# Two-stage transformer block stack with split-precision F32R matmuls

A Trainium2 kernel in Tile, and a series of changes to it. Each change is traced through the code, then its result is given.

The kernel runs two two-layer blocks over feature-major activations, first layers with Fourier, retention and gated products and then layers with pooling, attention and a feed-forward part. `Stream` fetches weights in units of eight 128 by 128 blocks: a sync DMA fills `raw`, ScalarE copies it to the F32R tile `hi`, and a subtraction leaves the remainder in `lo`, so that `mm3` adds three products per block in PSUM. `Ahead` scales chunks of `x` before the norm is known, multiplies them, and applies the row factors and the shift in `finish`. Temporary tiles come from `tt`, where each tag has the slot count that `cur["bufs"]` gives it. Data dependencies between accesses order the engines, while `follow`, `in_order` and `add_manual_dep` add scheduling edges where the code wants a fixed order on one engine.

## The inputs

The reference program's inputs, by name, type and shape:

~~~text
x: float32 [1, 256, 1024]
c: float32 [1, 1024]
norm1_g: float32 [2, 1024]
norm2_g: float32 [2, 1024]
ada_w: float32 [2, 1024, 6144]
ada_b: float32 [2, 6144]
w_in: float32 [2, 1024, 7168]
w_fourier: float32 [2, 1024, 1024]
w_ret: float32 [2, 1024, 1024]
w_out: float32 [2, 1024, 1024]
ffn_up: float32 [2, 1024, 5632]
conv_w: float32 [2, 3, 5632]
conv_b: float32 [2, 5632]
ffn_down: float32 [2, 2816, 1024]
final_g: float32 [1024]
c_2: float32 [1, 1024]
ctx_2: float32 [1, 256, 1024]
c_ctx_2: float32 [1024]
norm1_g_2: float32 [2, 1024]
norm2_g_2: float32 [2, 1024]
w_mod_2: float32 [2, 1024, 6144]
b_mod_2: float32 [2, 6144]
w_in_2: float32 [2, 1024, 5376]
w_pool_2: float32 [2, 4, 64, 64]
pool_scale_2: float32 [2, 256]
sgu_w_2: float32 [2, 4, 128, 128]
sgu_b_2: float32 [2, 4, 128]
na_rpb_2: float32 [2, 8, 15, 31]
w_pool_out_2: float32 [2, 256, 1024]
w_sgu_out_2: float32 [2, 256, 1024]
w_attn_out_2: float32 [2, 512, 1024]
w_o_2: float32 [2, 1024, 1024]
w_ff1_2: float32 [2, 1024, 4096]
w_ff2_2: float32 [2, 4096, 1024]
final_g_2: float32 [1024]
~~~

## The kernel

This version passes the check below. Parts that the changes do not touch are left out, as marked.

~~~python
from contextlib import ExitStack, contextmanager
import numpy as np
import concourse.bass as bass
import concourse.tile as tile
from concourse import mybir
from concourse.masks import make_identity
F32 = mybir.dt.float32
F32R = mybir.dt.float32r
AF = mybir.ActivationFunctionType
ALU = mybir.AluOpType
AX = mybir.AxisListType
D = 1024
T = 256
KT = D // 128
DFF1 = 2816
M1 = DFF1 // 128
DFF2 = 4096
NH = 8
EPS = 1e-6
NEG = -1e30
BLOCK = 128 * 128
_p, _k = np.arange(128)[:, None], np.arange(KT)[None, :]
RES = 512 * (_k // 4) + 128 * (_p // 32) + 32 * (_k % 4) + _p % 32
N_BLOCKS = (2 * (D * 7 * D + 3 * D * D + D * 2 * DFF1 + DFF1 * D)
            + D * 512 + 2 * (D * 5376 + D * D + D * D + 2 * D * DFF2)) // BLOCK
N_UNITS = N_BLOCKS // 8
ENDS = (2336 // 8, 3336 // 8, N_UNITS)
COLS = {}
# ... lines 29 to 33 left out
N_COLS = _n
ET = mybir.EngineType
PE, ACT, DVE = ET.PE, ET.Activation, ET.DVE
RATES1 = ((0.33, 0.45, 0.5, 0, 0.2, 0.75), (0.55, 0.55, 0.55, 0, 0.42, 0.9))
RATES2 = dict(pooling=0.1, attention=0.25, merge=1.7, out=1.2, ffn=1.9)
STEPS = (0.8, 0.5)
LOW_POOL, SQ_POOL = (1, 3, 5, 7), (3, 4, 5, 6)
class Stream:
    def __init__(self, nc, ws):
        self.nc, self.ws = nc, ws
        self.n = 0
        self.req = []
        self.units = {}
        self.ahead = 0
        self.later = []
        self.steps = []
        self.per_unit = self.credit = 1
    def pools(self, raws, ws, first=0):
        self.raws, self.wps = raws, ws
        self.u0 = -(-self.n // 8) + first
        self.apart = 0
    def _load(self, u, parts=None, raw=None):
        traced = self.nc.cur_bb.bb.instructions
        if parts is None:
            i = max(0, u - self.u0 - self.apart)
            raw = self.raws[i % len(self.raws)].tile([128, 1024], F32, name="wraw")
            wp = self.wps[i % len(self.wps)]
            hi = wp.tile([128, 1024], F32R, name="whi")
            lo = wp.tile([128, 1024], F32R, name="wlo")
        else:
            self.apart += 1
            hi, lo = parts[:, 0], parts[:, 1]
        self.nc.sync.dma_start(raw, self.ws[u])
        self.dma = traced[-1]
        self.nc.scalar.copy(hi, raw)
        self.cast = traced[-1]
        self.units[u] = hi, lo
        if parts is None:
            def low():
                self.nc.vector.tensor_sub(lo, raw, hi.bitcast(F32))
                self.sub = traced[-1]
        else:
            def low():
                self.nc.vector.tensor_sub(lo, raw, hi.bitcast(F32))
        return low
    def fetch(self):
        u = self.unit + 1
        while u in self.units:
            u += 1
        assert u not in ENDS
        return self._load(u)
    def _unit(self):
        u = self.unit = self.n // 8
        if u not in self.units:
            self._load(u)()
        self.hi, self.lo = self.units.pop(u)
        for v in range(u + 1, u + 1 + self.ahead):
            if v in ENDS:
                break
            if v not in self.units:
                self._load(v)()
        self.on_unit(u)
        due = [f for d, f in self.later if d <= u]
        self.later = [x for x in self.later if x[0] > u]
# ... lines 98 to 100 left out
        if self.steps and self.credit >= 1:
            self.credit -= 1
            self.steps.pop(0)()
    def defer(self, units, f):
        self.later.append((self.n // 8 + units, f))
    def flush(self):
# ... lines 107 to 121 left out
def build(ctx, tc, a, out):
    nc = tc.nc
    PS = bass.MemoryType.PSUM
    def pool(name, bufs=1, space=None, c=ctx):
        kw = {} if space is None else {"space": space}
        return c.enter_context(tc.tile_pool(name=name, bufs=bufs, reuse_waits="tile", **kw))
# ... lines 128 to 140 left out
    def tt(tag, name, shape, dt=F32):
        tag = cur["alias"].get(tag, tag)
        return cur["tp"].tile(list(shape), dt, name=name, tag=tag, bufs=cur["bufs"][tag])
    def gtile(shape, name):
        return gp.tile(list(shape), F32R, name=name, tag="g")
    @contextmanager
    def in_order(*engines):
        traced = nc.cur_bb.bb.instructions
        n = len(traced)
        yield
        last = {}
        for i in traced[n:]:
            if i.engine in engines:
                if i.engine in last:
                    tc.add_manual_dep(i, last[i.engine].name, mybir.DependencyInfo(mybir.DependencyClass.NoSync, mybir.DependencyReason.DATA),
                                      reason="in_order")
                last[i.engine] = i
    def mm3(o, lh, ll, rh, rl, start, stop):
        nc.tensor.matmul(o, lh, rh, start=start, stop=False)
        nc.tensor.matmul(o, lh, rl, start=False, stop=False)
        nc.tensor.matmul(o, ll, rh, start=False, stop=stop)
    def split(src, hi, lo):
        nc.scalar.copy(hi, src)
        nc.vector.tensor_sub(lo, src, hi.bitcast(F32))
    def late_split(src, hi, lo):
        def late():
            nc.scalar.copy(hi, src)
            follow(st.cast)
            nc.vector.tensor_sub(lo, src, hi.bitcast(F32))
            follow(st.sub)
        st.defer(1, late)
    def tiles(v):
        return [v[:, k, :] for k in range(v.shape[1])]
    ck = gl.tile([128, KT], F32, name="ck")
    nc.sync.dma_start(ck, a["ck"])
    cs = gl.tile([128, KT, 32], F32, name="cs")
    nc.gpsimd.memset(cs, 0.0)
    csil = gl.tile([128, KT], F32, name="csil")
    nc.scalar.activation(csil, ck, AF.Tanh, scale=0.5)
    nc.vector.scalar_tensor_tensor(out=csil, in0=csil, scalar=1.0, in1=ck, op0=ALU.add, op1=ALU.mult)
    nc.vector.tensor_scalar(out=cs[:, :, 0], in0=csil, scalar1=0.5, scalar2=None, op0=ALU.mult)
    cvec = {}
    junk = gl.tile([128, D], F32, name="junk")
    def silu(v):
        c, t = cvp.tile([128, D], F32, name="cvec"), modp.tile([128, D], F32, name="mraw")
        nc.sync.dma_start(c, a["cvec"][v])
        nc.scalar.activation(t, c, AF.Tanh, scale=0.5)
        nc.vector.tensor_scalar(out=c, in0=c, scalar1=0.5, scalar2=None, op0=ALU.mult)
        nc.vector.scalar_tensor_tensor(out=c, in0=t, scalar=1.0, in1=c, op0=ALU.add, op1=ALU.mult)
        cvec[v] = c
    ident = gl.tile([128, 128], F32, name="ident")
    make_identity(nc, ident)
    ones = gl.tile([128, 1], F32, name="ones")
    nc.vector.memset(ones, 1.0)
    mhalf = gl.tile([128, 2], F32, name="mhalf")
    nc.vector.memset(mhalf, -0.5)
    epsc = gl.tile([128, 1], F32, name="epsc")
    nc.vector.memset(epsc, EPS)
    cols = [gl.tile([128, COLS["conv_w"]], F32, name="colsa"), gl.tile([128, N_COLS - COLS["conv_w"]], F32, name="colsb")]
    def col(name, i, n=1):
        o = COLS[name] + i
        late = o >= COLS["conv_w"]
        o -= COLS["conv_w"] if late else 0
        return cols[late][:, o:o + n]
    mods = {}
    for b in range(2):
        for l in range(2):
            for p in range(6):
                mods[b, l, p] = gl.tile([128, 2 if b else 1, KT], F32, name=f"mod{b}{l}{p}")
    traced = nc.cur_bb.bb.instructions
    def follow(prev):
        tc.add_manual_dep(traced[-1], prev.name, mybir.DependencyInfo(mybir.DependencyClass.NoSync, mybir.DependencyReason.DATA), reason="pace")
    def gemv_wide(raw):
        ps = ps_at.tile([128, 512], F32, name="at")
# ... lines 215 to 220 left out
    def columns_wide(k, part):
        c = ps_at.tile([128, 512], F32, name="at")
# ... lines 223 to 226 left out
    def gemv(b, l, p, k):
        if l is None:
            return [lambda: None, lambda: silu(k)]
        raw = modp.tile([128, D], F32, name="mraw")
# ... lines 231 to 250 left out
    def on_unit(u):
        advance()
        pace["credit"] = min(pace["credit"] + pace["rate"], 3)
        while todo and pace["credit"] >= 1 + (todo[0][0] == 1):
            key = todo.pop(0)
            pace["credit"] -= 1 + (key[0] == 1)
            steps = gemv(*key)
            steps.pop(0)()
            if steps:
                flying.append((key, steps))
    st.on_unit = on_unit
    def need(b, l, p):
        while any(key[:3] == (b, l, p) for key in todo):
            key = todo.pop(0)
            flying.append((key, gemv(*key)))
        while any(key[:3] == (b, l, p) for key, _ in flying):
            advance()
        return mods[b, l, p]
    def fm(reqs, rhs, fresh=False, at=None):
        p = ps_mm.tile([128, 512], F32, name="mm")
        n = rhs[0][0].shape[-1]
        late = []
        for i, (r, (xh, xl)) in enumerate(zip(reqs, rhs)):
            wh, wl = st.take(*r) if isinstance(r[0], str) else r
            if at and i in at:
                at[i]()
            if fresh:
                nc.tensor.matmul(p[:, :n], wh, xh, start=(i == 0), stop=False)
                nc.tensor.matmul(p[:, :n], wl, xh, start=False, stop=False)
                late.append((wh, xl))
            else:
                mm3(p[:, :n], wh, wl, xh, xl, i == 0, i == len(reqs) - 1)
        for i, (wh, xl) in enumerate(late):
            nc.tensor.matmul(p[:, :n], wh, xl, start=False, stop=(i == len(late) - 1))
        return p[:, :n]
    def two(reqs, rhs, put, then=(None, None), fresh=False):
        ws = [[st.take(*r) for r in q] for q in reqs]
        for s, f in zip((slice(0, 256), slice(256, 512)), then):
# ... lines 289 to 293 left out
    def tm(name, l, c0, h, tts, fresh=False):
        ps = [ps_mm.tile([128, 2, 256], F32, name="mm") for _ in range(len(tts) // 2)]
        late = []
        for k in range(KT):
            wh, wl = st.take(name, l, 128 * k, c0, 2)
            for j, t in enumerate(tts):
                o = ps[j // 2][:, j % 2, :]
                xh, xl = h(k, slice(t * 128, t * 128 + 128))
                last = k == KT - 1 and j % 2 == 1
                nc.tensor.matmul(o, xh, wh, start=(k == 0 and j % 2 == 0), stop=False)
                if fresh:
                    late.append((o, xl, wh, last))
                else:
                    nc.tensor.matmul(o, xl, wh, start=False, stop=False)
                nc.tensor.matmul(o, xh, wl, start=False, stop=last and not fresh)
        for o, xl, wh, last in late:
            nc.tensor.matmul(o, xl, wh, start=False, stop=last)
        return ps
    def tms(name, l, c0, h, pre, fms):
        ps = [ps_mm.tile([128, 2, 256], F32, name="mm") for _ in range(4)]
        pf = [ps_s.tile([128, 2, 256], F32, name="sc") for _ in fms]
        ws, wf = {}, {}
        def lows(c, k):
            for t in range(2):
                nc.tensor.matmul(ps[c][:, t, :], h(k, slice(t * 128, t * 128 + 128))[1], ws[c, k][0], start=False, stop=(k == KT - 1 and t == 1))
        def lows_fm(i, k):
            for j in range(2):
                nc.tensor.matmul(pf[i][:, j, :], wf[i, j, k][0], h(k, slice(0, 256))[1], start=False, stop=(k == KT - 1 and j == 1))
        def take(k, parts=(0, 1)):
            for c in range(4 if 0 in parts else 0):
                ws[c, k] = st.take(name, l, 128 * k, c0 + 256 * c, 2)
            for i, f in enumerate(fms if 1 in parts else ()):
                for j in range(2):
                    wf[i, j, k] = st.take(name, l, 128 * k, f + 128 * j)
        pre(-1, -1, take)
        for c in range(4):
            for t in range(2):
                nc.tensor.matmul(ps[c][:, t, :], h(0, slice(t * 128, t * 128 + 128))[0], ws[c, 0][0], start=(t == 0), stop=False)
        for k in range(KT):
            for c in range(4):
                pre(k, c, take)
                wh, wl = ws[c, k]
                for t in range(2):
                    xh = h(k, slice(t * 128, t * 128 + 128))[0]
                    if k:
                        nc.tensor.matmul(ps[c][:, t, :], xh, wh, start=False, stop=False)
                    nc.tensor.matmul(ps[c][:, t, :], xh, wl, start=False, stop=False)
                lows(c, k)
            for i in range(len(fms)):
                pre(k, 4 + i, take)
                for j in range(2):
                    wh, wl = wf[i, j, k]
                    xh = h(k, slice(0, 256))[0]
                    nc.tensor.matmul(pf[i][:, j, :], wh, xh, start=(k == 0 and j == 0), stop=False)
                    nc.tensor.matmul(pf[i][:, j, :], wl, xh, start=False, stop=False)
                lows_fm(i, k)
        return ps, pf
    def sq_sums(xs, scale=None, tag="sq", meanwhile=None, run=True):
        acc = tt(tag, "acc", (128, 256))
        parts = [acc]
        for k, x in enumerate(xs):
            sq = acc if k == 0 else tt(tag, "sq", (128, 256))
            kw = {} if scale is None else dict(scale=scale[:, k:k + 1])
            if k == KT - 1 and scale is None:
                nc.vector.tensor_mul(sq, x, x)
            else:
                nc.scalar.activation(sq, x, AF.Square, **kw)
            if 0 < k < KT - 1:
                (nc.gpsimd if k in SQ_POOL else nc.vector).tensor_tensor(out=acc, in0=acc, in1=sq, op=ALU.add)
            elif k:
                parts.append(sq)
        if meanwhile:
            meanwhile()
        sums = lambda: token_sums(parts)
        return sums() if run else sums
    def token_sums(parts):
        ps = ps_s.tile([128, 512], F32, name="sc")
        for i, p in enumerate(parts):
            for t in range(2):
                nc.tensor.matmul(ps[:, t:t + 1], p[:, 128 * t:128 * t + 128], ones[:, 0:1],
                                 start=(i == 0 and t == 0), stop=(i == len(parts) - 1 and t == 1))
        return ps[:, 0:2]
    def rsqrt_cols(v):
        m = smp.tile([128, 2], F32, name="rs_v")
        r = smp.tile([128, 2], F32, name="rs_r")
        nc.scalar.activation(m, v, AF.Identity, scale=1.0 / D, bias=epsc)
        nc.gpsimd.tensor_tensor(out=r, in0=m, in1=mhalf, op=ALU.pow)
        return r
    def to_rows(r):
        bc = ps_at.tile([128, 512], F32, name="at")
        for t in range(2):
            nc.tensor.matmul(bc[:, 128 * t:128 * t + 128], r[:, t:t + 1].broadcast_to((128, 128)), ident, start=True, stop=True)
        return bc[:, 0:256]
    def gain(sc, g):
        A = smp.tile([128, KT], F32, name="nA")
        nc.vector.scalar_tensor_tensor(out=A, in0=sc, scalar=1.0, in1=g, op0=ALU.add, op1=ALU.mult)
        return A
    def modulation(xs, A, bc, sh, dst):
        tags = cur["nus"]
        lag = min(len(tags), KT) - 1
# ... lines 394 to 409 left out
    def norm_mod(xs, g, sc, sh, dst):
        A = gain(sc, g)
        return modulation(xs, A, to_rows(rsqrt_cols(sq_sums(xs))), sh, dst)
    class Ahead:
        def __init__(self, tags, xs, A, n=1, squares=False):
            self.A, self.xs = A, xs
            self.parts = [] if squares else None
            self.y = [v[:, i] for v in [tt(t, "y", (128, n, 2, 258), F32R) for t in tags] for i in range(n)]
            self.n = 0
        def upto(self, n):
            for k in range(self.n, n):
                if self.parts is not None:
                    self.square(k)
                hi, lo, A = self.y[k][:, 0, 0:256], self.y[k][:, 1, 0:256], self.A[:, k:k + 1]
                nc.scalar.activation(hi, self.xs[k], AF.Copy, scale=A)
                nc.vector.scalar_tensor_tensor(out=lo, in0=self.xs[k], scalar=A, in1=hi.bitcast(F32), op0=ALU.mult, op1=ALU.subtract)
            self.n = n
        def square(self, k):
            sq = tt("sq", "sq" if k else "acc", (128, 256))
            if k == KT - 1:
                nc.vector.tensor_mul(sq, self.xs[k], self.xs[k])
            else:
                nc.scalar.activation(sq, self.xs[k], AF.Square)
            if 0 < k < KT - 1:
                nc.vector.tensor_add(self.parts[0], self.parts[0], sq)
            else:
                self.parts.append(sq)
        def shift(self, sh):
            self.sh = sh
            for k, y in enumerate(self.y):
                v = sh[:, k:k + 1].broadcast_to((128, 2))
                nc.gpsimd.tensor_copy(y[:, 0, 256:258], v)
                nc.gpsimd.tensor_tensor(out=y[:, 1, 256:258], in0=v, in1=y[:, 0, 256:258].bitcast(F32), op=ALU.subtract)
        def product(self, req, at=None):
            return fm(req, [(y[:, 0, :], y[:, 1, :]) for y in self.y], at=at)
        def run(self, reqs, dst, to=None):
            if self.parts is None:
                sums = sq_sums(self.xs, run=False)
                box = []
                ats = [{4: lambda: box.append(sums())}, {1: lambda: self.rows(box[0])}, {}]
                ps = [self.product(r, at) for r, at in zip(reqs, ats)]
                steps = self.steps(dst)
                run(steps[:1])
                out = [self.finish(ps[0])]
                run(steps[1:])
                return out + [self.finish(p) for p in ps[1:]]
            box = []
            def factors():
                box.append(rsqrt_cols(token_sums(self.parts)))
                st.fetch()()
            ps = [self.product(reqs[0], {3: factors}), self.product(reqs[1], {1: lambda: self.rows(box[0], True)})]
            near = st.unit + 2 not in st.units
            low = [st.fetch()]
            steps = self.steps(dst)
            run(steps[:2])
            to = to or [None] * len(reqs)
            out = [self.finish(ps[0], to[0])]
            run(steps[2:4])
            if near:
                low.pop()()
            run(steps[4:KT - 1])
            for r in reqs[2:]:
                if near:
                    low.append(st.fetch())
                ps.append(self.product(r))
            run(steps[KT - 1:KT])
            out.append(self.finish(ps[1], to[1]))
            run(steps[KT:KT + 2])
            if near:
                low.pop(0)()
            run(steps[KT + 2:])
            run(low)
            return out + [self.finish(p, t) for p, t in zip(ps[2:], to[2:])]
        def rows(self, r, factors=False):
            self.bc = tt("ro", "bc", (128, 256))
            nc.scalar.copy(self.bc, to_rows(r if factors else rsqrt_cols(r)))
        def steps(self, dst):
            return modulation(self.xs, self.A, self.bc, self.sh, dst)
        def finish(self, p, to=None, func=AF.Identity, scale=1.0):
            s = smp.tile([128, 1], F32, name="shw")
            nc.vector.tensor_scalar(out=s, in0=p[:, 256:257], scalar1=scale, scalar2=None, op0=ALU.mult)
            t = tt("r", "t", (128, 256))
            nc.vector.tensor_mul(t, p[:, 0:256], self.bc)
            to = t if to is None else to
            nc.scalar.activation(to, t, func, bias=s, scale=scale)
            return to
    def run(steps):
        for f in steps:
            f()
    def half(src):
        h = smp.tile([128, KT], F32, name="ghalf")
        nc.vector.tensor_scalar(out=h, in0=src, scalar1=0.5, scalar2=None, op0=ALU.mult)
        return h
    def rstd_col(var, mul=1.0):
        v = smp.tile([128, 1], F32, name="rc_v")
        r = smp.tile([128, 1], F32, name="rc_r")
# ... lines 506 to 508 left out
    x = xp.tile([128, KT, T], F32, name="x")
    hq = [None, None]
    hcol = lambda k, s: (hq[k // 4][0][:, k % 4, s], hq[k // 4][1][:, k % 4, s])
    with ExitStack() as c1:
# ... lines 513 to 515 left out
        cur.update(tp=pool("t1", 1, c=c1), bufs=dict(
            A=2, B=2, C=1, kv=2, vh=2, vl=2, qh=2, ql=2, sg=2, dm=1, sm=1, yn=1, r=4, ro=2, gt=4, go=2, nu=3), alias=dict(sq="r", sqb="gt"), nus=["nu"] * 3 + ["go"] * 2 + ["gt"] * 3)
# ... lines 518 to 521 left out
        def startup(dst):
            A = smp.tile([128, KT], F32, name="nA")
# ... lines 524 to 526 left out
            def load(k):
                raw = tt(wide[k][0], "mraw8", (128, KT, 256)) if k < 7 else gp.tile([128, KT, 256], F32, name="mraw8", tag="g")
# ... lines 529 to 543 left out
            def sums():
                ps = ps_s.tile([128, 512], F32, name="sc")
# ... lines 546 to 587 left out
        rope = k1.tile([128, 2, 256], F32, name="rope1")
# ... lines 589 to 591 left out
        def load_constants(dep):
            after(rope[:, 0, 0:1], dep)
            nc.scalar.dma_start(rope, a["rope1"])
            for nm, w in (("dft1a", 256), ("dft1b", 256), ("dft2", 256)):
                raw = tt("vh", "dftraw", (128, 512))
                after(raw[:, 0:1], dep)
                nc.scalar.dma_start(raw[:, :w], a[nm])
                dh = k1.tile([128, w], F32R, name=nm + "h")
                dl = k1.tile([128, w], F32R, name=nm + "l")
                split(raw[:, :w], dh, dl)
                dft[nm] = (dh, dl)
        cos, sin = rope[:, 0, :], rope[:, 1, :]
        def aside():
            return [v[:, j] for v in [tt(t, "ah", (128, 2, 256)) for t in ("dm", "sm")] for j in range(2)]
        def ahead1(b, l, p, g):
            return Ahead(["qh", "qh", "ql", "ql", "vh", "vh", "vl", "vl"], tiles(x), gain(need(b, l, p)[:, 0, :], col(g, 8 * l, 8)), squares=True)
        for l in range(2):
            hh, hl = gtile(S8, "hh"), gtile(S8, "hl")
            dst = lambda k: (hh[:, k, :], hl[:, k, :])
            if l == 0:
                pre = startup(dst)
            rhs = [(hh[:, k, :], hl[:, k, :]) for k in range(KT)]
            hk = lambda k, s: (hh[:, k, s], hl[:, k, s])
            win = lambda c0: [("w_in", l, 128 * k, c0) for k in range(KT)]
            def rotary(c0, dst, ps=None):
                p1, p2 = ps or (fm(win(c0), rhs), fm(win(c0 + 128), rhs))
                for j, (ca, cb, op) in enumerate(((cos, sin, ALU.subtract), (sin, cos, ALU.add))):
                    ta = tt("r", "ra", (128, 256))
                    tb = tt("r", "rb", (128, 256))
                    nc.vector.tensor_mul(ta, p1, ca)
                    nc.vector.tensor_mul(tb, p2, cb)
                    o = tt("ro", "ro", (128, 256))
                    nc.vector.tensor_tensor(out=o, in0=ta, in1=tb, op=op)
                    hi, lo = dst(j)
                    split(o, hi, lo)
            if l:
                pace["rate"] = 0
                y.shift(need(0, l, 0)[:, 0, :])
                first = y.run([win(c + 128 * j) for c in (2 * D, D) for j in range(2)], dst, aside())
                pinned.close()
                kv0 = tt("kv", "kv", (128, 4, 2, 256), F32R)
                rotary(None, lambda j: (kv0[:, 0, j, :], kv0[:, 1, j, :]), first[:2])
            pace["rate"] = 0
            Uh, Ul = tt("A", "Uh", (128, 2, D), F32R), tt("A", "Ul", (128, 2, D), F32R)
            yfh, yfl = tt("B", "yfh", S8, F32R), tt("B", "yfl", S8, F32R)
            def fourier(g):
                gs = slice(128 * g, 128 * g + 128)
                v = ps_s.tile([128, 512], F32, name="sc")
# ... lines 640 to 645 left out
                def second():
                    y = ps_at.tile([128, 512], F32, name="at")
# ... lines 648 to 659 left out
            def gate_tanh(p):
                th = tt("gt", "gt", (128, 256))
                nc.scalar.activation(th, p, AF.Tanh, scale=0.5)
                return th
            us, ths = [], []
            if l == 0:
                with in_order(PE, ACT, DVE):
                    us, lg = tms("w_in", l, 0, hk, pre, (5 * D, 5 * D + 256))
                st.ahead = 1
            for c in range(4):
                p = us[c] if us else tm("w_in", l, 256 * c, hk, (0, 1), fresh=c == 0)[0]
                if c == 0:
                    pace["rate"] = RATES1[l][0]
                    if l == 0:
                        load_constants(mods[0, 0, 0][:, 0, 7:8])
# ... lines 675 to 680 left out
            def gated(c0, nm, lead, rr, put, ths=()):
                ths = list(ths)
                def logits(m):
                    ths.append(gate_tanh(fm(win(c0 + 128 * m), rhs)))
                for m in range(len(ths), lead):
                    logits(m)
                for m in range(KT):
                    pb = fm([(nm, l, 128 * k, 128 * m) for k in range(KT)], rr)
                    put(m, ths[m], pb)
                    if m + lead < KT:
                        logits(m + lead)
            pace["rate"] = RATES1[l][1]
            yr = {}
            def retention(h, kv, qh, ql, box):
# ... lines 695 to 697 left out
                sps = ps_s.tile([128, 512], F32, name="sc")
# ... lines 699 to 707 left out
                def second():
                    y = ps_at.tile([128, 2, 256], F32, name="at")
# ... lines 710 to 714 left out
                    for it in range(2):
                        bs = smp.tile([128, 6], F32, name="bs")
                        mv = smp.tile([128, 2], F32, name="mv")
# ... lines 718 to 720 left out
                        nm = smp.tile([128, 1], F32, name="nmr")
# ... lines 722 to 724 left out
                    def third():
                        tps = ps_at.tile([128, 2, 256], F32, name="at")
# ... lines 727 to 760 left out
            def put(m, th, pb):
                o = tt("go", "go", (128, 256))
                nc.vector.scalar_tensor_tensor(out=o, in0=th, scalar=1.0, in1=pb, op0=ALU.add, op1=ALU.mult)
                nc.vector.tensor_add(o, o, gf[:, m, :])
                split(o, mh[:, m, :], ml[:, m, :])
            def early_unit(i, tag):
                newest = st.cast
                low = st._load((2336 * l // 2 + 640) // 8 + i, tt(tag, "wx", (128, 2, 1024), F32R), modp.tile([128, D], F32, name="mraw"))
                follow(newest)
                def late():
                    newest = st.sub
                    neg = len(traced)
                    low()
                    tc.add_manual_dep(traced[neg], newest.name, mybir.DependencyInfo(mybir.DependencyClass.NoSync, mybir.DependencyReason.DATA), reason="pace")
                st.defer(1, late)
            gated(6 * D, "w_ret", 4, [(yr["h"][:, k, :], yr["l"][:, k, :]) for k in range(KT)], put)
            g1 = half(need(0, l, 2)[:, 0, :])
            y = ahead1(0, l, 4, "norm2_g")
            h2, l2 = gtile(S8, "hh"), gtile(S8, "hl")
            y.shift(need(0, l, 3)[:, 0, :])
            up = lambda i: [("ffn_up", l, 128 * k, 128 * i) for k in range(KT)]
            pace["rate"] = RATES1[l][3]
            def residual_out(m):
                p = fm([("w_out", l, 128 * k, 128 * m) for k in range(KT)], [(mh[:, k, :], ml[:, k, :]) for k in range(KT)])
                nc.vector.scalar_tensor_tensor(out=x[:, m, :], in0=p, scalar=g1[:, m:m + 1], in1=x[:, m, :], op0=ALU.mult, op1=ALU.add)
                y.upto(m + 1)
            for m in range(KT - 1):
                residual_out(m)
                if m in (0, 2, 4):
                    early_unit(m // 2, "C" if m == 4 else "kv")
            st.fetch()()
            pace["rate"] = 0
            with in_order(PE, ACT, DVE):
                residual_out(KT - 1)
                first = y.run([up(0), up(M1), up(1)], lambda k: (h2[:, k, :], l2[:, k, :]), aside())
            rhs2 = [(h2[:, k, :], l2[:, k, :]) for k in range(KT)]
            hid = []
            st.ahead = 2
            for m in range(M1):
                pace["rate"] = RATES1[l][4] if m > 2 else 0
                z = []
                for ab in range(2):
                    i = ab * M1 + m
                    p = first.pop(0) if first else fm(up(i), rhs2, fresh=m == 1)
                    w = lambda t: col("conv_w", (l * 3 + t) * 44 + i)
                    zz = tt("r", "z", (128, 256))
# ... lines 807 to 812 left out
                if m % 8 == 0:
                    tg = ("A", "kv", "B")[m // 8]
                    fh, fl = tt(tg, "fh", S8, F32R), tt(tg, "fl", S8, F32R)
                o = tt("go", "gb", (128, 256))
                nc.vector.tensor_mul(o, ga, z[1])
                (late_split if m < M1 - 1 else split)(o, fh[:, m % 8, :], fl[:, m % 8, :])
                hid.append((fh[:, m % 8, :], fl[:, m % 8, :]))
            st.ahead = 1
            g2 = need(0, l, 5)[:, 0, :]
            if l == 1:
                hq = [(gtile((128, 4, 512), "hh"), gtile((128, 4, 512), "hl")) for _ in range(2)]
# ... lines 824 to 828 left out
                def context_mod(rows):
                    sc, sh = need(1, 0, 1)[:, 1, :], need(1, 0, 0)[:, 1, :]
                    run(modulation(tiles(cx), gain(sc, col("norm1_g_2", 0, 8)), rows, sh, lambda k: hcol(k, slice(256, 512))))
                st.defer(13, context_sums)
            for m in range(KT):
                pace["rate"] = RATES1[l][5] if m < (7 if l else 6) else 0
                if l == 0 and m == 5:
                    y = ahead1(0, 1, 1, "norm1_g")
                if l == 0 and m == KT - 1:
                    st.fetch()()
                    pinned = ExitStack()
                    pinned.enter_context(in_order(PE, ACT, DVE))
                p = fm([("ffn_down", l, 128 * k, 128 * m) for k in range(M1)], hid)
                nc.vector.scalar_tensor_tensor(out=x[:, m, :], in0=p, scalar=g2[:, m:m + 1], in1=x[:, m, :], op0=ALU.mult, op1=ALU.add)
                if l == 0 and m >= 5:
                    y.upto(m + 1)
            st.flush()
        closing = sq_sums(tiles(x)), sq_sums(tiles(x), col("final_g", 0, 8), "sqb")
# ... lines 847 to 850 left out
    for l in range(2):
        with ExitStack() as c2:
            both = l == 0
            N = 512 if both else 256
# ... lines 855 to 861 left out
            st.per_unit = STEPS[l]
            k2 = pool(f"k2{l}", c=c2)
            cur.update(tp=pool(f"t2{l}", 1, c=c2), bufs=dict(
                po=1, so=1, ao=2, vv=2, kk=2, qq=2, pt=2, P=3, bias=2, gt=2 if both else 4, go=2, r=4, ro=2, nu=5), alias=dict(sq="r", vn="P"), nus=["nu"] * 5)
            rope = k2.tile([128, 2, 256], F32, name="rope2")
            nc.scalar.dma_start(rope, a["rope2"])
            cos, sin = rope[:, 0, :], rope[:, 1, :]
            icnt = k2.tile([128, 2, 256], F32, name="icnt")
# ... lines 870 to 872 left out
            swh = k2.tile([128, 512], F32R, name="swh")
            swl = k2.tile([128, 512], F32R, name="swl")
# ... lines 875 to 877 left out
            wph = k2.tile([128, 256], F32R, name="wph")
            wpl = k2.tile([128, 256], F32R, name="wpl")
            split(wpr, wph, wpl)
            sgb = k2.tile([128, 2, 128], F32, name="sgb")
            nc.scalar.dma_start(sgb, a["sgu_b"][l])
            def values(hf, tts, vv=None):
                vv = tt("vv", "vv", (128, 4, 4, 2, 64), F32R) if vv is None else vv
                for i, p in zip(tts[::2], tm("w_in_2", l, 1792 + 256 * hf, hcol, tts)):
                    split(p.rearrange("p t (h d) -> p t h d", d=64), vv[:, i:i + 2, :, 0, :], vv[:, i:i + 2, :, 1, :])
                return vv
            if both:
# ... lines 889 to 891 left out
                A = gain(sc[:, 0, :], g)
                Af = smp.tile([128, KT], F32, name="nA")
# ... lines 894 to 896 left out
                v2 = smp.tile([128, 2], F32, name="rs_w")
# ... lines 898 to 904 left out
                run(modulation(tiles(x), Af, row2, sh[:, 0, :], lambda k: hcol(k, slice(0, 256))))
                def close(k0):
                    for k in range(k0, k0 + 4):
                        nc.vector.scalar_tensor_tensor(out=x[:, k, :], in0=x[:, k, :], scalar=fg[:, k:k + 1], in1=row1, op0=ALU.mult, op1=ALU.mult)
# ... lines 909 to 920 left out
            def pool_out(j, pdr):
                pp = ps_at.tile([128, 512], F32, name="at")
# ... lines 923 to 954 left out
            def sgu(t, vnh, vnl):
                mx = ps_s.tile([128, 2, 256], F32, name="sc")
# ... lines 957 to 966 left out
            for t, p in enumerate([v[:, i, :] for v in tm("w_in_2", l, 512, hcol, range(nt)) for i in range(2)]):
                bs = smp.tile([128, 6], F32, name="bs")
                mv = smp.tile([128, 2], F32, name="mv")
# ... lines 970 to 978 left out
            def roped(p):
# ... lines 980 to 986 left out
                return o
            def scaled_split(src, hi, lo):
                nc.scalar.activation(hi, src, AF.Copy, scale=0.125)
                nc.vector.scalar_tensor_tensor(out=lo, in0=src, scalar=0.125, in1=hi.bitcast(F32), op0=ALU.mult, op1=ALU.subtract)
            def soft(P, s, negm):
                sums = smp.tile([128, 1], F32, name="sums")
                nc.scalar.activation(P, s, AF.Exp, bias=negm, accum_out=sums)
                r = smp.tile([128, 1], F32, name="rsum")
# ... lines 995 to 1001 left out
            def attend(j, vv, kk, qq):
# ... lines 1003 to 1009 left out
                def lat(qt):
                    if j == 0 and qt == 0:
                        load_bias(0)
                    s = box["s"] = [ps_s.tile([128, 512], F32, name="sc") for _ in range(2)]
                    scores(s, slice(128 * qt, 128 * qt + 128), slice(0, 512))
                def lat_soft(qt):
                    for e, s in enumerate(box.pop("s")):
                        m1 = smp.tile([128, 1], F32, name="m1")
                        m2 = smp.tile([128, 1], F32, name="m2")
                        nm = smp.tile([128, 1], F32, name="nm")
# ... lines 1020 to 1023 left out
                        P = box[qt, e] = tt("P", "P", (128, 512))
# ... lines 1025 to 1027 left out
                def lat_t(qt):
                    qs = slice(128 * qt, 128 * qt + 128)
                    for e in range(2):
                        if qt == 0:
                            box["pt", e] = tt("pt", "pt", (128, 2, 4, 256), F32R)
                        t = ps_at.tile([128, 4, 128], F32, name="at")
# ... lines 1034 to 1036 left out
                def pv(pts, kts, cols_):
                    o = ps_at.tile([128, 2, 256], F32, name="at")
# ... lines 1039 to 1049 left out
                def con():
                    s = box["c"] = [ps_s.tile([128, 2, 256], F32, name="sc") for _ in range(2)]
                    for qt in range(2):
                        scores([v[:, qt, :] for v in s], slice(256 + 128 * qt, 384 + 128 * qt), slice(256, 512))
                def con_soft():
                    for e, s in enumerate(box.pop("c")):
                        mx = smp.tile([128, 2], F32, name="mx")
                        nc.vector.reduce_max(mx, s, axis=AX.X)
                        nc.vector.tensor_scalar(out=mx, in0=mx, scalar1=-1.0, scalar2=None, op0=ALU.mult)
                        P = box["P", e] = tt("P", "P", (128, 2, 256))
                        for qt in range(2):
                            soft(P[:, qt, :], s[:, qt, :], mx[:, qt:qt + 1])
                def con_t():
                    pc = box["pc"] = tt("pt", "pt", (128, 2, 2, 2, 256), F32R)
                    for e in range(2):
                        t = ps_at.tile([128, 2, 256], F32, name="at")
# ... lines 1066 to 1138 left out
            mrhs = [(mq[k // 4][0][:, k % 4, :], mq[k // 4][1][:, k % 4, :]) for k in range(KT)]
            def add_to(dst, p, g):
                nc.vector.scalar_tensor_tensor(out=dst, in0=p, scalar=g, in1=dst, op0=ALU.mult, op1=ALU.add)
            def residual(p, m, g):
                add_to(x[:, m, :], p[:, 0:256], g[0][:, m:m + 1])
                if both:
                    add_to(hc[m], p[:, 256:512], g[1][:, m:m + 1])
            def products(reqs, rr, g, y=None, dst=None):
                left = []
                for m in range(6 if both else KT):
                    pace["rate"] = RATES2["out"] if m < 6 else 0
                    residual(fm(reqs(m), rr), m, g)
                    if y:
                        y.upto(m + 1)
                if both:
                    pace["rate"] = 0
                    def put(i, s, p):
                        add_to((hc if s.start else tiles(x))[6 + i], p, g[s.start > 0][:, 6 + i:7 + i])
                        if not s.start:
                            y.upto(7 + i)
                        elif i == 0:
                            y.rows(left.pop())
                            left.extend(y.steps(dst))
                            run(left[:8])
                    for sums in two([reqs(6), reqs(7)], rr, put, (lambda: sq_sums(tiles(x)), None)):
                        left.append(sums)
                return left[8:]
            def context_norm(g, sc, sh, dst, ahead, mid):
                sums = sq_sums(hc, run=False)
                box = []
                ps = [ahead[0]({4: lambda: box.append(sums())})]
                rows = to_rows(rsqrt_cols(box[0]))
                steps = modulation(hc, gain(sc[:, 1, :], g), rows, sh[:, 1, :], lambda k: dst(k, slice(256, 512)))
                run(steps)
                ps.append(ahead[1]())
                run(mid)
                return ps + [f() for f in ahead[2:]]
            fq = [(gtile((128, 4, N), "hh"), gtile((128, 4, N), "hl")) for _ in range(2)]
            fcol = lambda k, s: (fq[k // 4][0][:, k % 4, s], fq[k // 4][1][:, k % 4, s])
            sc, sh = need(1, l, 4), need(1, l, 3)
            g = col("norm2_g_2", 8 * l, 8)
            lat = slice(0, 256)
            wo = lambda m: [("w_o_2", l, 128 * k, 128 * m) for k in range(KT)]
            A = gain(sc[:, 0, :], g)
            y = Ahead(["ao"] * 2, tiles(x), A, 4) if both else Ahead(["kk"] * 4 + ["qq"] * 2 + ["bias"] * 2, tiles(x), A)
            y.shift(sh[:, 0, :])
            left = products(wo, mrhs, (g1l, g1c) if both else (g1l,), y, lambda k: fcol(k, lat))
            rhs2 = [fcol(k, slice(0, N)) for k in range(KT)]
            per = 2048 // N
            bufs = ("vv", "vv", "ao", "ao", "po", "so", "pt", "pt") if both else ("vv", "vv", "pt", "pt")
            nb = 0
            ff1 = lambda m: [("w_ff1_2", l, 128 * k, 128 * m) for k in range(KT)]
            pace["rate"] = 0
            if both:
                ws = [[st.take(*r) for r in ff1(m)] for m in range(2)]
                first = context_norm(g, sc, sh, fcol, [lambda at=None, w=w: y.product(w, at) for w in ws], left)
                first = [y.finish(p) for p in first]
            else:
                first = y.run([ff1(m) for m in range(3)], lambda k: fcol(k, lat))
            def square(p, d):
                rl = tt("P", "rl", (128, p.shape[-1]))
                nc.vector.tensor_scalar(out=rl, in0=p, scalar1=0.0, scalar2=None, op0=ALU.max)
                r2 = tt("bias", "r2", (128, p.shape[-1]))
                nc.scalar.activation(r2, rl, AF.Square)
                split(r2, *d)
            for q in range(4):
# ... lines 1205 to 1225 left out
                else:
                    if both:
                        hq = [(gtile((128, 4, 512), "hh"), gtile((128, 4, 512), "hl")) for _ in range(2)]
                        g, sc, sh = col("norm1_g_2", 8, 8), need(1, 1, 1), need(1, 1, 0)
                        y = Ahead(["ao"] * 2, tiles(x), gain(sc[:, 0, :], g), 4)
                        y.shift(sh[:, 0, :])
                        left = products(ff2, hid, [g2[:, v, :] for v in range(2)], y, lambda k: hcol(k, lat))
                        ps = context_norm(g, sc, sh, hcol, [lambda at=None, r=gate_w(1, i, m): y.product(r, at) for m, i in ((0, 0), (0, 1), (1, 0))], left)
                        early = [y.finish(p, eg.tile([128, 256], F32, name=f"eg{i}"), AF.Tanh, 0.5) for i, p in enumerate(ps)]
                    else:
                        products(ff2, hid, (g2[:, 0, :],))
            if not both:
                bc = to_rows(rsqrt_cols(sq_sums(tiles(x))))
                for k in range(KT):
                    o = tt("nu" if k < 5 else "r", "fin", (128, T))
                    nc.vector.scalar_tensor_tensor(out=o, in0=x[:, k, :], scalar=col("final_g_2", k), in1=bc, op0=ALU.mult, op1=ALU.mult)
                    nc.sync.dma_start(out[k], o)
    assert not todo and st.n == N_BLOCKS, (len(todo), st.n, N_BLOCKS)
    return st.req
def _constants():
    f8, f4 = np.float64, np.float32
# ... lines 1247 to 1274 left out
def _layout(inp):
    f4 = np.float32
    A = {k: np.asarray(v) for k, v in inp.items()}
    r = dict(_constants())
    def fmaj(v):
        return np.ascontiguousarray(v.T[RES])
# ... lines 1281 to 1312 left out
K_RES = ("w_in", "ffn_up", "w_in_2", "w_ff1_2")
M_RES = ("w_out", "ffn_down", "w_o_2", "w_ff2_2")
# ... lines 1315 to 1321 left out
def make(inputs):
# ... lines 1323 to 1325 left out
    aps = {k: nc.dram_tensor("in_" + k, v.shape, mybir.dt.from_np(v.dtype), kind="ExternalInput").ap() for k, v in arrays.items()}
    aps["ws"] = nc.dram_tensor("in_ws", (N_UNITS, 128, 1024), F32, kind="ExternalInput").ap()
    out = nc.dram_tensor("out", (KT, 128, T), F32, kind="ExternalOutput").ap()
# ... lines 1329 to 1342 left out
~~~

## The check

Each version is built for the chip and then run in the instruction-level simulator with its race detector on. The run must end, and the outputs must be finite and agree with the reference within bounds. A version can fail by a data race (a PSUM bank conflict among them), a semaphore race, a deadlock, NaN or inf, wrong values, a read of memory that it has not written, or a refusal by the build. The simulator fills memory that was never written with NaN and refuses most reads of bytes that still belong to an earlier tile. Tile gives a tile its slot at its first write; tiles of one tag take their slots in the order in which the code first writes them, while other ready work may be reordered; a deadlock over slots is found when the kernel is built.

## Change 1, to the kernel above

~~~diff
--- before.py
+++ after.py
@@ -74,7 +74,8 @@
                 self.sub = traced[-1]
         else:
             def low():
-                self.nc.vector.tensor_sub(lo, raw, hi.bitcast(F32))
+                self.nc.scalar.activation(lo, hi.bitcast(F32), AF.Copy, scale=-1.0)
+                self.nc.gpsimd.dma_start(lo, self.ws[u], accum_op=ALU.add)
         return low
     def fetch(self):
         u = self.unit + 1
@@ -768,7 +769,7 @@
                 low = st._load((2336 * l // 2 + 640) // 8 + i, tt(tag, "wx", (128, 2, 1024), F32R), modp.tile([128, D], F32, name="mraw"))
                 follow(newest)
                 def late():
-                    newest = st.sub
+                    newest = st.cast
                     neg = len(traced)
                     low()
                     tc.add_manual_dep(traced[neg], newest.name, mybir.DependencyInfo(mybir.DependencyClass.NoSync, mybir.DependencyReason.DATA), reason="pace")
~~~

For units loaded through `parts`, the low part is formed by writing `-hi` into `lo` on ScalarE and adding `self.ws[u]` with an accumulating GpSimd DMA, and `late` takes its ordering edge from `st.cast`. Two things are to be checked: whether the accumulating DMA leaves `ws[u] - hi` in the F32R tile `lo` before any matmul reads it, and whether the edge from `st.cast` to `traced[neg]` fits the ScalarE order.

`_load` splits one F32R tile of `(128, 2, 1024)` into `hi` and `lo`. ScalarE copies `raw` to `hi`, `low` writes `-hi` to `lo`, and the GpSimd DMA adds `self.ws[u]`, the same 128 by 1024 words that `raw` was loaded from. By the Trainium skill's "DMA: Bandwidth & Descriptors", accumulate and cast are both GpSimd features and a float32r destination always casts, so `lo` holds `ws[u] - hi` as F32R. Activation, DMA and matmul touch the same bytes in turn, so each waits for the one before. For layer 0 the early units are 80 to 82, while `defer(1, late)` falls due at units 74, 76 and 78, before the first `up` product takes unit 80.

In `late`, `neg = len(traced)` precedes `low()`, so `traced[neg]` is the ScalarE activation. `st.cast` is a ScalarE copy traced before it. The edge joins two instructions of one engine and points from the later to the earlier, so it agrees with trace order and, slot waits apart, adds no circle.

Verdict: it passes the check.

Result: the version passed the check.

## Change 2, to the kernel above

This one passes the check and is taken as given; a later change starts from it.

~~~diff
--- before.py
+++ after.py
@@ -862,7 +862,7 @@
             st.per_unit = STEPS[l]
             k2 = pool(f"k2{l}", c=c2)
             cur.update(tp=pool(f"t2{l}", 1, c=c2), bufs=dict(
-                po=1, so=1, ao=2, vv=2, kk=2, qq=2, pt=2, P=3, bias=2, gt=2 if both else 4, go=2, r=4, ro=2, nu=5), alias=dict(sq="r", vn="P"), nus=["nu"] * 5)
+                po=1, so=1, ao=2, vv=2, kk=2, qq=2, pt=2, P=3, bias=2, gt=2 if both else 4, go=2, r=4, ro=2, nu=5), alias=dict(sq="r", vn="P"), nus=["nu"] * 5 + ([] if both else ["gt"] * 3))
             rope = k2.tile([128, 2, 256], F32, name="rope2")
             nc.scalar.dma_start(rope, a["rope2"])
             cos, sin = rope[:, 0, :], rope[:, 1, :]
~~~

## Change 3, on top of change 2

~~~diff
--- before.py
+++ after.py
@@ -34,7 +34,7 @@
 N_COLS = _n
 ET = mybir.EngineType
 PE, ACT, DVE = ET.PE, ET.Activation, ET.DVE
-RATES1 = ((0.33, 0.45, 0.5, 0, 0.2, 0.75), (0.55, 0.55, 0.55, 0, 0.42, 0.9))
+RATES1 = ((0.33, 0.45, 0.5, 0, 0.2, 0.85), (0.55, 0.55, 0.55, 0, 0.42, 0.9))
 RATES2 = dict(pooling=0.1, attention=0.25, merge=1.7, out=1.2, ffn=1.9)
 STEPS = (0.8, 0.5)
 LOW_POOL, SQ_POOL = (1, 3, 5, 7), (3, 4, 5, 6)
@@ -626,7 +626,6 @@
                     split(o, hi, lo)
             if l:
                 pace["rate"] = 0
-                y.shift(need(0, l, 0)[:, 0, :])
                 first = y.run([win(c + 128 * j) for c in (2 * D, D) for j in range(2)], dst, aside())
                 pinned.close()
                 kv0 = tt("kv", "kv", (128, 4, 2, 256), F32R)
@@ -835,6 +834,7 @@
                 if l == 0 and m == 5:
                     y = ahead1(0, 1, 1, "norm1_g")
                 if l == 0 and m == KT - 1:
+                    y.shift(need(0, 1, 0)[:, 0, :])
                     st.fetch()()
                     pinned = ExitStack()
                     pinned.enter_context(in_order(PE, ACT, DVE))
@@ -1145,11 +1145,18 @@
                     add_to(hc[m], p[:, 256:512], g[1][:, m:m + 1])
             def products(reqs, rr, g, y=None, dst=None):
                 left = []
-                for m in range(6 if both else KT):
-                    pace["rate"] = RATES2["out"] if m < 6 else 0
+                def product(m):
                     residual(fm(reqs(m), rr), m, g)
                     if y:
                         y.upto(m + 1)
+                for m in range(6 if both else KT - 1):
+                    pace["rate"] = RATES2["out"] if m < 6 else 0
+                    product(m)
+                if not both:
+                    if y.y:
+                        st.fetch()()
+                    pinned.enter_context(in_order(PE, ACT, DVE))
+                    product(KT - 1)
                 if both:
                     pace["rate"] = 0
                     def put(i, s, p):
@@ -1180,8 +1187,9 @@
             lat = slice(0, 256)
             wo = lambda m: [("w_o_2", l, 128 * k, 128 * m) for k in range(KT)]
             A = gain(sc[:, 0, :], g)
-            y = Ahead(["ao"] * 2, tiles(x), A, 4) if both else Ahead(["kk"] * 4 + ["qq"] * 2 + ["bias"] * 2, tiles(x), A)
+            y = Ahead(["ao"] * 2, tiles(x), A, 4) if both else Ahead(["kk"] * 4 + ["qq"] * 2 + ["bias"] * 2, tiles(x), A, squares=True)
             y.shift(sh[:, 0, :])
+            pinned = ExitStack()
             left = products(wo, mrhs, (g1l, g1c) if both else (g1l,), y, lambda k: fcol(k, lat))
             rhs2 = [fcol(k, slice(0, N)) for k in range(KT)]
             per = 2048 // N
@@ -1194,7 +1202,8 @@
                 first = context_norm(g, sc, sh, fcol, [lambda at=None, w=w: y.product(w, at) for w in ws], left)
                 first = [y.finish(p) for p in first]
             else:
-                first = y.run([ff1(m) for m in range(3)], lambda k: fcol(k, lat))
+                first = y.run([ff1(m) for m in range(3)], lambda k: fcol(k, lat), [tt(t, "ah", (128, 256)) for t in ("go", "go", "gt")])
+                pinned.close()
             def square(p, d):
                 rl = tt("P", "rl", (128, p.shape[-1]))
                 nc.vector.tensor_scalar(out=rl, in0=p, scalar1=0.0, scalar2=None, op0=ALU.max)
@@ -1233,13 +1242,16 @@
                         ps = context_norm(g, sc, sh, hcol, [lambda at=None, r=gate_w(1, i, m): y.product(r, at) for m, i in ((0, 0), (0, 1), (1, 0))], left)
                         early = [y.finish(p, eg.tile([128, 256], F32, name=f"eg{i}"), AF.Tanh, 0.5) for i, p in enumerate(ps)]
                     else:
-                        products(ff2, hid, (g2[:, 0, :],))
+                        y = Ahead([], tiles(x), None, squares=True)
+                        y.upto = lambda n: y.square(n - 1)
+                        products(ff2, hid, (g2[:, 0, :],), y)
             if not both:
-                bc = to_rows(rsqrt_cols(sq_sums(tiles(x))))
+                bc = to_rows(rsqrt_cols(token_sums(y.parts)))
                 for k in range(KT):
                     o = tt("nu" if k < 5 else "r", "fin", (128, T))
                     nc.vector.scalar_tensor_tensor(out=o, in0=x[:, k, :], scalar=col("final_g_2", k), in1=bc, op0=ALU.mult, op1=ALU.mult)
                     nc.sync.dma_start(out[k], o)
+                pinned.close()
     assert not todo and st.n == N_BLOCKS, (len(todo), st.n, N_BLOCKS)
     return st.req
 def _constants():
~~~

The last pass moves to the `squares=True` path of `Ahead`, with squares taken during `products` and its end pinned by `in_order`; one `y.shift` moves earlier and one rate rises. Two things are to be checked: whether every tile of tags `r`, `go` and `gt` can get its slot in the pinned order, and whether `y.parts` covers all eight final chunks of `x` when `token_sums` reads it.

The `ah` tiles of `y.run` take two of `go=2` and one of `gt=4`, beside the three `gt` tags in `nus`. In `r`, `acc` and the last `sq` hold two of four until `token_sums`. By these counts the three tags fit. `y.upto` calls `square` for chunks 0 to 7: chunk 0 opens `parts`, 1 to 6 are added to it, 7 is appended, so all eight are covered.

What decides is `["kk"] * 4` against `kk=2`. `shift` first writes `y[0]` and `y[1]`, filling both slots, and its `tensor_copy` into `y[2]` waits. All three products of `run` read every `y[k]`, so `y[0]` and `y[1]` are held until the product for `reqs[2]`.

In the version it starts from, that product's matmuls on `y[0]` could run before the first product's on `y[2]`. Now `pinned` spans `y.run`, and `in_order` chains every PE instruction traced inside it. The third product waits for the first product's matmul on `y[2]`, that matmul waits for a `kk` slot, and the slot waits for the third product. The circle is closed.

Verdict: it deadlocks.

Result: the version deadlocked.

~~~text
DeadlockException: Deadlock detected!
Tile y_21258 (needed by I-21268, InstTensorCopy from kernel.py::441) is waiting for a slot of tag 'kk' of pool 't21' (bufs=2); all of that tag's slots are held by y_21256, y_21257.
Tile wraw_21863 (needed by I-21866, InstDMACopy from kernel.py::66) is waiting for a slot of tag 'wraw' (without tag= or offset=, a tile's tag is its name) of pool 'raw3' (bufs=2); all of that tag's slots are held by wraw_21653, wraw_21685.
Tile wraw_21826 (needed by I-21829, InstDMACopy from kernel.py::66) is waiting for a slot of tag 'wraw' (without tag= or offset=, a tile's tag is its name) of pool 'rawa' (bufs=2); all of that tag's slots are held by wraw_21602, wraw_21789.
If the tiles on a line above must be live at the same time, raise bufs= for their tag or give some of them another tag.
[cut]
~~~

## Change 4, on top of change 1

~~~diff
--- before.py
+++ after.py
@@ -44,7 +44,7 @@
         self.n = 0
         self.req = []
         self.units = {}
-        self.ahead = 0
+        self.ahead = False
         self.later = []
         self.steps = []
         self.per_unit = self.credit = 1
@@ -52,19 +52,20 @@
         self.raws, self.wps = raws, ws
         self.u0 = -(-self.n // 8) + first
         self.apart = 0
-    def _load(self, u, parts=None, raw=None):
+    def _load(self, u, parts=None):
+        i = max(0, u - self.u0)
+        raw = self.raws[i % len(self.raws)].tile([128, 1024], F32, name="wraw")
         traced = self.nc.cur_bb.bb.instructions
+        self.nc.sync.dma_start(raw, self.ws[u])
+        self.dma = traced[-1]
         if parts is None:
-            i = max(0, u - self.u0 - self.apart)
-            raw = self.raws[i % len(self.raws)].tile([128, 1024], F32, name="wraw")
+            i = max(0, i - self.apart)
             wp = self.wps[i % len(self.wps)]
             hi = wp.tile([128, 1024], F32R, name="whi")
             lo = wp.tile([128, 1024], F32R, name="wlo")
         else:
             self.apart += 1
             hi, lo = parts[:, 0], parts[:, 1]
-        self.nc.sync.dma_start(raw, self.ws[u])
-        self.dma = traced[-1]
         self.nc.scalar.copy(hi, raw)
         self.cast = traced[-1]
         self.units[u] = hi, lo
@@ -75,7 +76,7 @@
         else:
             def low():
                 self.nc.scalar.activation(lo, hi.bitcast(F32), AF.Copy, scale=-1.0)
-                self.nc.gpsimd.dma_start(lo, self.ws[u], accum_op=ALU.add)
+                self.nc.gpsimd.dma_start(lo.bitcast(F32), self.ws[u], accum_op=ALU.add)
         return low
     def fetch(self):
         u = self.unit + 1
@@ -88,11 +89,8 @@
         if u not in self.units:
             self._load(u)()
         self.hi, self.lo = self.units.pop(u)
-        for v in range(u + 1, u + 1 + self.ahead):
-            if v in ENDS:
-                break
-            if v not in self.units:
-                self._load(v)()
+        if self.ahead and u + 1 not in ENDS and u + 1 not in self.units:
+            self._load(u + 1)()
         self.on_unit(u)
         due = [f for d, f in self.later if d <= u]
         self.later = [x for x in self.later if x[0] > u]
@@ -480,7 +478,7 @@
                 low.pop(0)()
             run(steps[KT + 2:])
             run(low)
-            return out + [self.finish(p, t) for p, t in zip(ps[2:], to[2:])]
+            return out + [self.finish(p) for p in ps[2:]]
         def rows(self, r, factors=False):
             self.bc = tt("ro", "bc", (128, 256))
             nc.scalar.copy(self.bc, to_rows(r if factors else rsqrt_cols(r)))
@@ -602,8 +600,6 @@
                 split(raw[:, :w], dh, dl)
                 dft[nm] = (dh, dl)
         cos, sin = rope[:, 0, :], rope[:, 1, :]
-        def aside():
-            return [v[:, j] for v in [tt(t, "ah", (128, 2, 256)) for t in ("dm", "sm")] for j in range(2)]
         def ahead1(b, l, p, g):
             return Ahead(["qh", "qh", "ql", "ql", "vh", "vh", "vl", "vl"], tiles(x), gain(need(b, l, p)[:, 0, :], col(g, 8 * l, 8)), squares=True)
         for l in range(2):
@@ -628,7 +624,7 @@
             if l:
                 pace["rate"] = 0
                 y.shift(need(0, l, 0)[:, 0, :])
-                first = y.run([win(c + 128 * j) for c in (2 * D, D) for j in range(2)], dst, aside())
+                first = y.run([win(c + 128 * j) for c in (2 * D, D) for j in range(2)], dst)
                 pinned.close()
                 kv0 = tt("kv", "kv", (128, 4, 2, 256), F32R)
                 rotary(None, lambda j: (kv0[:, 0, j, :], kv0[:, 1, j, :]), first[:2])
@@ -666,7 +662,7 @@
             if l == 0:
                 with in_order(PE, ACT, DVE):
                     us, lg = tms("w_in", l, 0, hk, pre, (5 * D, 5 * D + 256))
-                st.ahead = 1
+                st.ahead = True
             for c in range(4):
                 p = us[c] if us else tm("w_in", l, 256 * c, hk, (0, 1), fresh=c == 0)[0]
                 if c == 0:
@@ -764,16 +760,6 @@
                 nc.vector.scalar_tensor_tensor(out=o, in0=th, scalar=1.0, in1=pb, op0=ALU.add, op1=ALU.mult)
                 nc.vector.tensor_add(o, o, gf[:, m, :])
                 split(o, mh[:, m, :], ml[:, m, :])
-            def early_unit(i, tag):
-                newest = st.cast
-                low = st._load((2336 * l // 2 + 640) // 8 + i, tt(tag, "wx", (128, 2, 1024), F32R), modp.tile([128, D], F32, name="mraw"))
-                follow(newest)
-                def late():
-                    newest = st.cast
-                    neg = len(traced)
-                    low()
-                    tc.add_manual_dep(traced[neg], newest.name, mybir.DependencyInfo(mybir.DependencyClass.NoSync, mybir.DependencyReason.DATA), reason="pace")
-                st.defer(1, late)
             gated(6 * D, "w_ret", 4, [(yr["h"][:, k, :], yr["l"][:, k, :]) for k in range(KT)], put)
             g1 = half(need(0, l, 2)[:, 0, :])
             y = ahead1(0, l, 4, "norm2_g")
@@ -785,20 +771,20 @@
                 p = fm([("w_out", l, 128 * k, 128 * m) for k in range(KT)], [(mh[:, k, :], ml[:, k, :]) for k in range(KT)])
                 nc.vector.scalar_tensor_tensor(out=x[:, m, :], in0=p, scalar=g1[:, m:m + 1], in1=x[:, m, :], op0=ALU.mult, op1=ALU.add)
                 y.upto(m + 1)
+            spare = [lambda: tt("kv", "wx", (128, 2, 1024), F32R)] * 2 + [lambda: tt("C", "wx", (128, 2, 1024), F32R)]
             for m in range(KT - 1):
+                if m % 2:
+                    st._load(st.unit + KT + 1 - m + m // 2, spare[m // 2]())()
                 residual_out(m)
-                if m in (0, 2, 4):
-                    early_unit(m // 2, "C" if m == 4 else "kv")
             st.fetch()()
             pace["rate"] = 0
             with in_order(PE, ACT, DVE):
                 residual_out(KT - 1)
-                first = y.run([up(0), up(M1), up(1)], lambda k: (h2[:, k, :], l2[:, k, :]), aside())
+                first = y.run([up(0), up(M1), up(1)], lambda k: (h2[:, k, :], l2[:, k, :]))
             rhs2 = [(h2[:, k, :], l2[:, k, :]) for k in range(KT)]
             hid = []
-            st.ahead = 2
             for m in range(M1):
-                pace["rate"] = RATES1[l][4] if m > 2 else 0
+                pace["rate"] = RATES1[l][4] if m else 0
                 z = []
                 for ab in range(2):
                     i = ab * M1 + m
@@ -818,7 +804,6 @@
                 nc.vector.tensor_mul(o, ga, z[1])
                 (late_split if m < M1 - 1 else split)(o, fh[:, m % 8, :], fl[:, m % 8, :])
                 hid.append((fh[:, m % 8, :], fl[:, m % 8, :]))
-            st.ahead = 1
             g2 = need(0, l, 5)[:, 0, :]
             if l == 1:
                 hq = [(gtile((128, 4, 512), "hh"), gtile((128, 4, 512), "hl")) for _ in range(2)]
~~~

Early units are loaded through `spare` with `raw` from `self.raws`, `st.ahead` becomes a flag, `aside` goes, and the accumulating DMA writes `lo.bitcast(F32)`. Two things are to be checked: whether the four `r` slots can hold the outputs of `y.run` until read while `rotary` takes `ra` and `rb`, and whether the F32R matmuls may read `lo` after a DMA through an F32 view.

For `l == 1`, `y.run` gets four requests and no `to`, so every `finish` keeps its result in `t = tt("r", "t", (128, 256))`. The squares, aliased to `r`, are read by `token_sums` inside the first product and leave. Four `t` tiles then fill `r=4`.

`rotary` is called with `first[:2]` and asks the same tag for `ra`, so `nc.vector.tensor_mul(ta, p1, ca)` needs a fifth slot. `first[0]` and `first[1]` are its `p1` and `p2`, read in both passes of the `j` loop, so neither is free before this `ra` is written. `first[2]` and `first[3]` stay in the list for use after the call. `ra` waits for a slot of `r`, and `r` waits for `ra`: a deadlock.

`lo.bitcast(F32)` is a second risk: it drops the cast that the Trainium skill's "DMA: Bandwidth & Descriptors" gives a float32r destination. It does not decide here: a deadlock over slots is found when the kernel is built.

Verdict: it deadlocks.

Result: the version deadlocked.

~~~text
DeadlockException: Deadlock detected!
Tile cvec_9247 (needed by I-9249, InstDMACopy from kernel.py::185) is waiting for a slot of tag 'cvec' (without tag= or offset=, a tile's tag is its name) of pool 'cv' (bufs=2); all of that tag's slots are held by cvec_8594, cvec_974.
Tile dm_7991 (needed by I-7992, InstDMACopy from kernel.py::694) is waiting for a slot of tag 'dm' (without tag= or offset=, a tile's tag is its name) of pool 't1' (bufs=1); all of that tag's slots are held by dm_7048.
Tile ra_6501 (needed by I-6503, InstTensorTensor from kernel.py::618) is waiting for a slot of tag 'r' of pool 't1' (bufs=4); all of that tag's slots are held by t_6393, t_6478, t_6492, t_6497.
[cut]
~~~
